# A change to a kernel

A Trainium2 kernel in Tile. Each change is traced through the code before it is run; then its result is given, and at the end why.

## The inputs

From the reference program:

~~~python
D_MODEL = 1024
BATCH = 1
SEQ = 256
DEPTH = 2
DEC_BATCH = 8
DEC_SEQ = 1
PAST_LEN = 2048
PAGE_SIZE = 128
MIX_DIM = D_MODEL
DN_DIM = MIX_DIM // 2
POOL_DIM = MIX_DIM - DN_DIM
DN_HEADS = 4
DN_HEAD_DIM = DN_DIM // DN_HEADS
QKV_DIM = 3 * DN_DIM
CONV_W = 4
CHUNK = 64
POOL_WINDOWS = (2, 4, 8, 16)
POOL_GROUPS = len(POOL_WINDOWS)
POOL_GROUP_DIM = POOL_DIM // POOL_GROUPS
POOL_BUF = max(POOL_WINDOWS) - 1
D_FF = 2816
IN_DIM = QKV_DIM + DN_DIM + 2 * DN_HEADS + POOL_DIM
DN_ALPHA = (2.0 * DEPTH) ** 0.25
DN_BETA = (8.0 * DEPTH) ** -0.25
LN_EPS = 1e-5
RMS_EPS = 1e-6
L2_EPS = 1e-6
kernel_name = "hymba_gdn_pool_macaron_deepnorm_step"
_drawn_inputs = setup_inputs
def setup_inputs(seed: int = 0) -> dict:
    key = jax.random.key(seed)
    ks = iter(jax.random.split(key, 40))
    f32 = jnp.float32
    nrm = lambda shape, scale: jax.random.normal(next(ks), shape, f32) * scale
    inp = {}
    inp['x_prompt'] = nrm((BATCH, SEQ, D_MODEL), 1.0)
    inp['x_sample'] = nrm((DEC_BATCH, DEC_SEQ, D_MODEL), 1.0)
    inp['state_delta'] = nrm((DEPTH, DEC_BATCH, DN_HEADS, DN_HEAD_DIM, DN_HEAD_DIM), 0.05)
    inp['state_conv'] = nrm((DEPTH, DEC_BATCH, CONV_W - 1, QKV_DIM), 1.0)
    inp['state_pool'] = nrm((DEPTH, DEC_BATCH, POOL_BUF, POOL_DIM), 1.0)
    inp['ln1_g'] = 1.0 + nrm((DEPTH, D_MODEL), 0.02)
    inp['ln1_b'] = nrm((DEPTH, D_MODEL), 0.02)
    inp['ffn1_w_gate'] = nrm((DEPTH, D_MODEL, D_FF), D_MODEL ** -0.5)
    inp['ffn1_w_up'] = nrm((DEPTH, D_MODEL, D_FF), D_MODEL ** -0.5)
    inp['ffn1_w_down'] = nrm((DEPTH, D_FF, D_MODEL), DN_BETA * D_FF ** -0.5)
    inp['w_in'] = nrm((DEPTH, D_MODEL, IN_DIM), D_MODEL ** -0.5)
    inp['conv_w'] = nrm((DEPTH, CONV_W, QKV_DIM), CONV_W ** -0.5)
    inp['a_log'] = jnp.log(jax.random.uniform(next(ks), (DEPTH, DN_HEADS), f32, 1.0, 16.0))
    dt = jnp.exp(jax.random.uniform(next(ks), (DEPTH, DN_HEADS), f32, math.log(1e-3), math.log(1e-1)))
    inp['dt_bias'] = dt + jnp.log(-jnp.expm1(-dt))
    inp['onorm_g'] = 1.0 + nrm((DEPTH, DN_HEAD_DIM), 0.02)
    inp['pool_w'] = nrm((DEPTH, POOL_GROUPS, POOL_GROUP_DIM, POOL_GROUP_DIM), POOL_GROUP_DIM ** -0.5)
    inp['pool_scale'] = 1.0 + nrm((DEPTH, POOL_DIM), 0.05)
    inp['w_out'] = nrm((DEPTH, MIX_DIM, D_MODEL), DN_BETA * MIX_DIM ** -0.5)
    inp['ln2_g'] = 1.0 + nrm((DEPTH, D_MODEL), 0.02)
    inp['ln2_b'] = nrm((DEPTH, D_MODEL), 0.02)
    inp['ffn2_w_gate'] = nrm((DEPTH, D_MODEL, D_FF), D_MODEL ** -0.5)
    inp['ffn2_w_up'] = nrm((DEPTH, D_MODEL, D_FF), D_MODEL ** -0.5)
    inp['ffn2_w_down'] = nrm((DEPTH, D_FF, D_MODEL), DN_BETA * D_FF ** -0.5)
    inp['ln3_g'] = 1.0 + nrm((DEPTH, D_MODEL), 0.02)
    inp['ln3_b'] = nrm((DEPTH, D_MODEL), 0.02)
    return inp
def setup_inputs(seed=0):
    import zlib
    import numpy as np
    out = dict(_drawn_inputs(seed))
    spreads = {}
    factors = {'onorm_g': 21.853, 'pool_scale': 3.8}
    for name, (base, spread) in spreads.items():
        noise = np.random.default_rng([zlib.crc32(name.encode()), seed]).standard_normal(out[name].shape)
        drawn = base * np.exp(spread * noise) if base else spread * noise
        out[name] = __import__('jax').numpy.asarray(drawn.astype(out[name].dtype))
    for name, factor in factors.items():
        out[name] = (out[name] * factor).astype(out[name].dtype)
    return out
~~~

## The kernel

This version passes the check below. Parts that the changes do not touch are left out, as marked.

~~~python
from contextlib import ExitStack, nullcontext
import numpy as np
import concourse.bass as bass
import concourse.tile as tile
from concourse import mybir
from concourse._compat import with_exitstack
F32 = mybir.dt.float32
F32R = mybir.dt.float32r
AF = mybir.ActivationFunctionType
ALU = mybir.AluOpType
AX = mybir.AxisListType
PSUM = bass.MemoryType.PSUM
P = 128
D = 1024
KD = D // P
SEQ = 256
NB = 8
T = SEQ + NB
# ... lines 19 to 26 left out
EXT = 15 + SEQ + 16 * NB
NLEV = 7
WB = 3
XB = 3
SB = 3
C_ID = 0
C_M1024 = 128
C_LE = 256
# ... lines 35 to 44 stand in the diff
S_ON = S_PS + 4
S_AL = S_ON + 1
S_DT = S_AL + 4
NSM = S_DT + 4
def constants():
    c = np.zeros((P, NCST), np.float32)
    i = np.arange(P)
    c[:, C_ID:C_ID + P] = np.eye(P)
    c[:, C_M1024:C_M1024 + P] = 1.0 / 1024.0
# ... lines 54 to 60 stand in the diff
            j = j[:, 0].reshape(-1)
            m = (i[:, None] // 2 == j[None, :] // 2) & (i[:, None] % 2 == 1)
        else:
            j = j[:, 1].reshape(-1)
            m = (i[:, None] // (2 * z) == j[None, :] // (2 * z)) & (i[:, None] % (2 * z) < z)
        c[:, C_NEG + lv * 64:C_NEG + (lv + 1) * 64] = -1.0 * m
    for g in range(4):
        w = 2 << g
        c[:, C_INV + 16 * g:C_INV + 16 * g + 16] = 1.0 / np.minimum(w, np.arange(16) + 1)
# ... lines 70 to 75 stand in the diff
    nc = tc.nc
    cpool = ctx.enter_context(tc.tile_pool(name="cpool", bufs=1))
    wpool = ctx.enter_context(tc.tile_pool(name="wpool", bufs=1))
    lpool = ctx.enter_context(tc.tile_pool(name="lpool", bufs=1))
    psm = ctx.enter_context(tc.tile_pool(name="psm", bufs=4, space=PSUM))
    psa = ctx.enter_context(tc.tile_pool(name="psa", bufs=4, space=PSUM))
    ctx.enter_context(tc.manual_schedule(engines={mybir.EngineType.PE}))
    cst = cpool.tile([P, NCST], F32, name="cst")
# ... lines 84 to 87 left out
    RH = cpool.tile([P, KD, T + 2], F32R, name="RH")
    RL = cpool.tile([P, KD, T + 2], F32R, name="RL")
# ... lines 90 to 93 left out
    def ident(n=P):
        return cst[:n, C_ID:C_ID + n]
    def behind(ins):
        return nullcontext() if ins is None else tc.issue_after(ins.ins)
    def tables(name):
        tc.keep_in_program_order(nc.scalar.preload_act_table_set(name))
    def rsqrt(r, v, t):
# ... lines 101 to 103 left out
        nc.vector.scalar_tensor_tensor(t, t, -0.5, r, ALU.mult, ALU.mult)
        nc.vector.scalar_tensor_tensor(r, t, 1.5, r, ALU.add, ALU.mult)
    def split(hi, lo, src):
        ins = nc.scalar.activation(hi, src, AF.Copy)
        nc.vector.tensor_sub(lo, src, hi.bitcast(F32))
        return ins
# ... lines 110 to 116 stand in the diff
                if self.pos == len(self.units):
                    return
                src, extra, pool_lo = self.units[self.pos]
                self.pos += 1
                raw = wpool.tile([P, 2, KD, P], F32, name="wraw", tag="wraw", bufs=3)
# ... lines 122 to 128 left out
                elif self.pos == 2:
# ... lines 130 to 133 left out
                for i in range(2):
                    x = extra + i if extra is not None and extra + i < XB else None
                    if x is not None:
                        hi = self.xp.tile([P, KD, P], F32R, name=f"xhi{x}")
                        lo = self.xp.tile([P, KD, P], F32R, name=f"xlo{x}")
                    else:
                        hi = wpool.tile([P, KD, P], F32R, name="whi", tag="whi", bufs=WB)
                        lo = wpool.tile([P, KD, P], F32R, name="wlo", tag="wlo", bufs=WB)
                    for a0, a1 in cuts:
                        h, r = hi[:, a0:a1], raw[:, i, a0:a1]
                        with behind(self.after_hi):
                            self.last_hi = nc.scalar.activation(h, r, AF.Copy)
                        if i in pool_lo:
                            nc.gpsimd.tensor_sub(lo[:, a0:a1], r, h.bitcast(F32))
                        else:
# ... lines 149 to 155 stand in the diff
                    self.ready.append((hi, lo))
        def flush(self, after):
            for low in self.deferred:
                low(after)
            self.deferred.clear()
# ... lines 161 to 164 left out
        def ahead(self, n):
            while len(self.ready) < n and self.pos < len(self.units):
# ... lines 167 to 177 left out
    W = Weights(units)
    def mm3(ps, w, k, xh, xl, first, last):
        hi, lo = w
        nc.tensor.matmul(ps, hi[:, k, :], xh, start=first, stop=False)
        nc.tensor.matmul(ps, hi[:, k, :], xl, start=False, stop=False)
        nc.tensor.matmul(ps, lo[:, k, :], xh, start=False, stop=last)
# ... lines 184 to 188 left out
    class Norm:
# ... lines 190 to 199 left out
        def columns(self):
            gv, bv = (sm[:, self.l, c:c + 8] for c in (self.c, self.c + 8))
            nc.scalar.activation(RH[:, :, T], gv, AF.Copy, scale=-1.0)
            nc.scalar.activation(RH[:, :, T + 1], bv, AF.Copy)
            nc.vector.scalar_tensor_tensor(RL[:, :, T], gv, -1.0, RH[:, :, T].bitcast(F32), ALU.mult, ALU.subtract)
            nc.vector.tensor_sub(RL[:, :, T + 1], bv, RH[:, :, T + 1].bitcast(F32))
        def shifted(self, m, eng2):
            y = X[:, m, :]
            sq = lpool.tile([P, T], F32, name="sq", tag="sq", bufs=4)
# ... lines 209 to 216 stand in the diff
                nc.gpsimd.tensor_add(self.acc1, X[:, 0, :], y)
                eng2.tensor_add(self.acc2, self.sq0, sq)
            elif m < KD - 1 or self.fold:
                nc.gpsimd.tensor_add(self.acc1, self.acc1, y)
                (eng2 if m < KD - 1 else nc.vector).tensor_add(self.acc2, self.acc2, sq)
            else:
                self.last = sq
        def set_shift(self, p, scale):
            self.shift = lpool.tile([P, T], F32, name="shift", tag="shift")
            nc.scalar.activation(self.shift, p, AF.Copy, scale=scale)
        def add_scaled(self, m, ps, scale):
# ... lines 228 to 232 left out
            nc.vector.scalar_tensor_tensor(y, y, scale, ps, ALU.mult, ALU.add)
# ... lines 234 to 238 left out
        def shift4(self):
            p = psa.tile([P, T], F32, name="pss", tag="ax")
            nc.tensor.matmul(p, cst[:, C_M1024:C_M1024 + P], self.s4, start=True, stop=True)
# ... lines 242 to 247 left out
        def before(self, m, scale):
            if m >= 4:
                nc.vector.scalar_tensor_tensor(X[:, m, :], X[:, m, :], scale, self.shift, ALU.mult, ALU.subtract)
        def centre(self):
            p = psa.tile([P, T], F32, name="psh", tag="ax")
# ... lines 253 to 259 left out
        def add(self, m, ps):
            if m == 0:
                self.columns()
            with tc.high_priority():
                nc.vector.tensor_add(X[:, m, :], ps, X[:, m, :])
                self.shifted(m, nc.vector)
        def stats(self):
            ones = cst[:, C_M1024:C_M1024 + P]
            p1 = psa.tile([P, T], F32, name="ps1", tag="ax")
            p2 = psa.tile([P, T], F32, name="ps2", tag="ax")
            nc.tensor.matmul(p1, ones, self.acc1, start=True, stop=self.fold)
            nc.tensor.matmul(p2, ones, self.acc2, start=True, stop=self.fold)
            if not self.fold:
                nc.tensor.matmul(p1, ones, X[:, KD - 1, :], start=False, stop=True)
                nc.tensor.matmul(p2, ones, self.last, start=False, stop=True)
# ... lines 275 to 277 left out
            nc.scalar.activation(self.dmu, p1, AF.Copy)
            var = lpool.tile([P, T], F32, name="var", tag="shift")
            self.var_op = nc.vector.scalar_tensor_tensor(var, p2, self.eps, m2, ALU.add, ALU.subtract)
            self.rstd = lpool.tile([P, T], F32, name="rstd", tag="rstd")
            with tc.high_priority():
                rsqrt(self.rstd, var, lpool.tile([P, T], F32, name="lnv", tag="s4"))
        def normalise(self):
# ... lines 285 to 287 left out
            for m in range(KD):
                y, h = X[:, m, :], HH[:, m, :]
                nc.vector.scalar_tensor_tensor(y, y, self.g(m), self.rstd, ALU.mult, ALU.mult)
                if m in self.on_pool:
                    nc.scalar.activation(y, y, AF.Identity, bias=self.b(m))
                    nc.scalar.activation(h, y, AF.Copy)
                    nc.gpsimd.tensor_sub(HL[:, m, :], y, h.bitcast(F32))
                else:
                    nc.scalar.activation(h, y, AF.Identity, bias=self.b(m))
                    nc.vector.scalar_tensor_tensor(HL[:, m, :], y, self.b(m), h.bitcast(F32), ALU.add, ALU.subtract)
# ... lines 298 to 301 left out
        def output(self, out):
# ... lines 303 to 306 left out
            for m in (0, 1, 2, 6, 3, 7, 4, 5):
# ... lines 308 to 312 left out
                else:
                    nc.vector.scalar_tensor_tensor(y, y, self.g(m), self.rstd, ALU.mult, ALU.mult)
                    if m > 3:
                        nc.vector.tensor_scalar(y, y, self.b(m), None, ALU.add)
# ... lines 317 to 321 left out
        def raw_product(self, w, nm):
            ps = psm.tile([P, T + 2], F32, name="p" + nm, tag="mm")
            for k in range(KD):
                mm3(ps, w, k, RH[:, k, :], RL[:, k, :], k == 0, k == KD - 1)
            return ps
        def settle(self, ps):
            c = lpool.tile([P, 2], F32, name="fc", tag="fc", bufs=4)
            nc.scalar.activation(c, ps[:, T:T + 2], AF.Copy)
            y = lpool.tile([P, T], F32, name="fa", tag="fa", bufs=2)
            nc.vector.scalar_tensor_tensor(y, self.dmu, c[:, 0:1], ps[:, 0:T], ALU.mult, ALU.add)
            nc.vector.tensor_mul(y, y, self.rstd)
            return y, c[:, 1:2]
    def ffn(src, norm, xnext):
        with tc.tile_pool(name="fp", bufs=1, reuse_waits="tile") as fp:
            gh = [fp.tile([P, T], F32R, name=f"gh{m}") for m in range(KF)]
            gl = [fp.tile([P, T], F32R, name=f"gl{m}") for m in range(KF)]
            def gate(m, y, bias, u, ubias):
# ... lines 339 to 344 left out
                else:
                    nc.scalar.activation(sg, y, AF.Silu, bias=bias)
                    nc.vector.scalar_tensor_tensor(gt, u, ubias, sg, ALU.add, ALU.mult)
                split(gh[m], gl[m], gt)
            first = 0
            if src is not None:
                g0 = src.raw_product(W.get(), "g")
                src.stats()
                W.after, W.after_hi = src.var_op, src.rh_op
# ... lines 354 to 363 left out
            for m in range(first, KF):
                W.ahead(4)
                W.after = W.after_hi = None
# ... lines 367 to 373 left out
            for m in range(KD):
                W.ahead(6 if m > 5 and xnext else 4)
                if m > 4:
                    norm.before(m, 2.0 * ALPHA)
                ps = psm.tile([P, T], F32, name="pd", tag="mm")
                for k in range(KF):
# ... lines 380 to 383 left out
                    if m == 4 and k == 10:
                        norm.shift4()
                        norm.before(m, 2.0 * ALPHA)
                norm.add_scaled(m, ps, 2.0 * ALPHA)
    def mixer(l, src, norm, xstack):
        with tc.tile_pool(name="mp", bufs=1, reuse_waits="tile") as mp:
            cw = lambda j, i: sm[:, l, S_CW + 4 * j + i:S_CW + 4 * j + i + 1]
            sc = lambda name, tag=None: mp.tile([P, 3, H], F32, name=name, tag=tag or name)
            scT = mp.tile([P, 12, 3, NB], F32, name="scT")
# ... lines 393 to 397 left out
            pre = mp.tile([P, 12, NB], F32, name="pre")
            ptmp = mp.tile([P, 12, NB], F32, name="ptmp")
            cwv = sm[:, l, S_CW:S_CW + 48].rearrange("p (j i) -> p j i", i=4)
            tap = lambda i: cwv[:, :, i:i + 1].to_broadcast([P, 12, NB])
# ... lines 402 to 408 left out
            def conv(y, j):
                c = ct[j] = mp.tile([P, T], F32, name=f"c{j}", tag=f"c{j}")[:, 0:SEQ]
                nc.scalar.activation(c, y[:, 0:SEQ], AF.Copy, scale=cw(j, 3))
                nc.scalar.activation(stg[:, j, :], y[:, SEQ - 3:T], AF.Copy)
                for d in (1, 2, 3):
                    nc.vector.scalar_tensor_tensor(c[:, d:SEQ], y[:, 0:SEQ - d], cw(j, 3 - d), c[:, d:SEQ],
                                                   ALU.mult, ALU.add)
# ... lines 416 to 428 left out
            nc.scalar.activation(wb[:, :, 0:8], wba, AF.Copy)
# ... lines 430 to 443 left out
            mp2 = m2stack.enter_context(tc.tile_pool(name="mp2", bufs=1, side="right", reuse_waits="tile"))
# ... lines 445 to 448 left out
            def v_tile(j, after):
                W.defer = j == 3
                W.ahead(2)
                W.defer = False
# ... lines 453 to 456 left out
            mh = [None] * 4 + [RH[:, k, 0:T] for k in range(4)]
            ml = [None] * 4 + [RL[:, k, 0:T] for k in range(4)]
            def p_tile(g):
# ... lines 460 to 464 left out
                nc.scalar.activation(ext[:, 15:15 + SEQ], ps[:, 0:SEQ], AF.Copy)
                smp = ext[:, 15 + SEQ:].rearrange("p (b i) -> p b i", i=16)
                nc.scalar.activation(smp[:, :, 15], ps[:, SEQ:], AF.Copy)
                nc.scalar.dma_start(out=a["o_ptail"][l, g], in_=ext[:, SEQ:])
                cur, lo = ext, 0
                for s in range(g + 1):
                    nx = mp.tile([P, EXT], F32, name="wsum", tag="wsum", bufs=2)
                    d = 1 << s
                    nc.gpsimd.tensor_add(nx[:, lo + d:], cur[:, lo + d:], cur[:, lo:EXT - d])
                    cur, lo = nx, lo + d
                pend[g] = ext, smp, cur
            def p_map(g):
                ext, smp, cur = pend[g]
# ... lines 478 to 484 stand in the diff
                                                   ALU.mult, ALU.subtract)
                    nc.vector.tensor_mul(dm[:, 0:16], cur[:, 15:31], cst[:, C_INV + 16 * g:C_INV + 16 * g + 16])
                    nc.vector.tensor_sub(dm[:, 0:16], dm[:, 0:16], ext[:, 15:31])
                py = psa.tile([P, T], F32, name="py", tag="ax")
                nc.tensor.matmul(py, pw[:, g, :], dm, start=True, stop=True)
                yp = mp.tile([P, T], F32, name="yp", tag="tmp", bufs=4)
                nc.scalar.activation(yp, py, AF.Copy, scale=sm[:, l, S_PS + g:S_PS + g + 1])
                split(mh[4 + g], ml[4 + g], yp)
            q_tile(0)
            pba = psa.tile([P, T], F32, name="pba", tag="ax")
# ... lines 495 to 499 left out
            with tc.high_priority():
                nc.scalar.activation(bar[:, :T], pba[32:40], AF.Copy)
# ... lines 502 to 506 left out
            pbt = psa.tile([P, 3, 8], F32, name="pbt", tag="ax")
            for t in range(3):
                nc.tensor.transpose(pbt[:, t, :], bar[:, t * P:(t + 1) * P], ident(8))
            with tc.high_priority():
# ... lines 511 to 516 left out
                dtb = sm[:, l, S_DT:S_DT + 4].unsqueeze(1).to_broadcast([P, 3, H])
                nc.vector.tensor_add(xa, bat[:, :, 4:8], dtb)
                nc.vector.scalar_tensor_tensor(e_, xa, -1.0, xa, ALU.mult, ALU.max)
# ... lines 520 to 527 left out
                for n in (13, 11, 9, 7, 5, 3):
                    nc.vector.scalar_tensor_tensor(p_, p_, 1.0 / n, y_, ALU.add, ALU.mult)
                nc.vector.scalar_tensor_tensor(p_, p_, 1.0, s_, ALU.add, ALU.mult)
                nc.vector.tensor_scalar_max(xa, xa, 0.0)
                nc.vector.scalar_tensor_tensor(xa, p_, 2.0, xa, ALU.mult, ALU.add)
                gg = sc("gg")
                nc.vector.tensor_mul(gg, xa, nega.unsqueeze(1).to_broadcast([P, 3, H]))
# ... lines 535 to 537 left out
                nc.scalar.activation(gp[:, 0].bitcast(F32R), gg[:, 0:2, :], AF.Copy)
                nc.vector.tensor_sub(gp[:, 1], gg[:, 0:2, :], gp[:, 0])
                ad = mp.tile([NB, 2, H, NB], F32, name="ad")
                as_ = mp.tile([NB, H], F32, name="as_")
                nc.scalar.activation(as_, gg[:NB, 2, :], AF.Exp)
                for i, v in ((0, as_), (1, beta[:NB, 2, :])):
                    nc.vector.tensor_mul(ad[:, i], v.unsqueeze(2).to_broadcast([NB, H, NB]),
                                         ident(NB).unsqueeze(1).to_broadcast([NB, H, NB]))
# ... lines 546 to 554 left out
            lemask = cst[:, C_LE:C_LE + P].unsqueeze(1).to_broadcast([P, H, P])
            with tc.high_priority():
                for t in range(2):
                    for i in range(2):
                        gm = gms[t, i] = mp2.tile([P, H, P], F32R, name="gm", tag=f"{'TU'[t]}{i}")
                        nc.vector.tensor_mul(gm, lemask, gp[:, i, t, :].unsqueeze(2).to_broadcast([P, H, P]))
            for j, (t, msk) in enumerate(((0, gto[:, 1]), (1, gto[:, 0]), (1, gto[:, 1]))):
                pd = psa.tile([P, H, P], F32, name="pdiff", tag="ax")
# ... lines 563 to 568 left out
            nc.gpsimd.tensor_mul(DT[:, :, P:2 * P], DT[:, :, P:2 * P], DT[:, :, P - 1:P].to_broadcast([P, H, P]))
# ... lines 570 to 574 left out
            ssa = mp.tile([P, 2 * H + 2 * H * NB], F32, name="ssa")
# ... lines 576 to 578 left out
            ke = [mp2.tile([P, H, P], F32, name=f"ke{b}") for b in range(2)]
            def sumsq(tiles, dst, keep, t):
                p = psa.tile([P, H, P], F32, name="psq", tag="ax")
                for h in range(H):
                    nc.tensor.transpose(p[:, h, :], tiles[h][:, t * P:(t + 1) * P], ident())
                sq = mp2.tile([P, H, P], F32, name="sq5", tag=f"sq{t}")
                nc.scalar.activation(sq, p, AF.Square)
                if keep is not None:
                    nc.scalar.activation(keep[t], p, AF.Copy)
                nc.vector.tensor_reduce(dst[:, t], sq, AX.X, ALU.add)
# ... lines 589 to 595 left out
            with tc.high_priority():
# ... lines 597 to 599 left out
            norm.centre()
            def scores(dst, rhs, h):
                p1 = psa.tile([P, 3 * P], F32, name="psc", tag="ax")
                nc.tensor.matmul(p1[:, 0:256], ck[h][:, 0:P], rhs, start=True, stop=True)
                nc.tensor.matmul(p1[:, 256:384], ck[h][:, P:2 * P], rhs[:, P:SEQ], start=True, stop=True)
                for i, sl in enumerate((slice(0, 256), slice(256, 384))):
                    nc.vector.scalar_tensor_tensor(dst[:, h, sl], p1[:, sl], wsc[:, i, h:h + 1], DT[:, h, sl],
                                                   ALU.mult, ALU.mult)
            MT = mp.tile([P, H, 3 * P], F32, name="MT")
            for h in range(H):
                with tc.high_priority():
# ... lines 611 to 613 left out
            def run(steps):
                for f in steps:
                    f()
            dec = mp.tile([P, 12, NB], F32, name="dec")
            dsq = mp.tile([P, 12, NB], F32, name="dsq")
# ... lines 619 to 646 left out
            HB = H * NB
            Ss = [None] * H
            dtile = lambda nm, n=HB: mp.tile([P, n], F32, name=nm)
            hb = lambda t: t.rearrange("p (h b) -> p h b", b=NB)
            flat = lambda t: t.rearrange("p h b -> p (h b)")
            dk, dq, dv_ = (flat(dec[:, i:i + 4]) for i in (0, 4, 8))
            ab, qk, us, o8 = dtile("ab", 2 * HB), dtile("qk"), dtile("us"), dtile("o8")
# ... lines 654 to 656 left out
            def s_load(h):
                S = Ss[h] = (mp.tile([P, NB, P], F32, name="S", tag="S", bufs=SB) if h else
                             mp2.tile([P, NB, P], F32, name="S0"))
                nc.sync.dma_start(out=S, in_=a["sdelta"][l, h])
            def decode_sums():
                nc.vector.tensor_copy(kq.rearrange("p (h c) -> p h c", h=H)[:, :, 0:2 * NB]
                                      .rearrange("p h (i b) -> p h i b", i=2),
                                      dec[:, 0:8].rearrange("p (i h) b -> p h i b", i=2))
                pa = psa.tile([P, 2 * HB], F32, name="pa", tag="ax")
                nc.tensor.matmul(pa, cst[:NB, C_ONE:C_ONE + P], ad, start=True, stop=True)
                nc.vector.tensor_copy(ab, pa)
                p = psa.tile([P, 3 * HB], F32, name="pds", tag="ax")
                nc.tensor.matmul(p, cst[:, C_ONE:C_ONE + P], dsq, start=True, stop=True)
# ... lines 670 to 673 left out
            def s_read(x):
                p = psa.tile([2 * HB, 4, P], F32, name="psk", tag="ax")
# ... lines 676 to 679 left out
                def last():
                    reads((2, 3))
                    for b in range(4):
                        own = cst[0:2 * HB, C_DG + 4 * x + b:C_DG + 4 * x + b + 1]
                        if x + b == 0:
                            nc.vector.tensor_scalar(skt, p[:, b, :], own, None, ALU.mult)
                        else:
                            nc.vector.scalar_tensor_tensor(skt, p[:, b, :], own, skt, ALU.mult, ALU.add)
                    for h in range(H):
                        s = Ss[h][:, 4 * x:4 * x + 4, :]
                        nc.gpsimd.tensor_mul(s, s, ab[:, h * NB + 4 * x:h * NB + 4 * x + 4].unsqueeze(2)
                                             .to_broadcast([P, 4, P]))
                return lambda: reads((0, 1)), last
            def s_turn():
                p = psa.tile([P, 2 * HB], F32, name="pskt", tag="ax")
                nc.tensor.transpose(p, skt, ident(2 * HB))
# ... lines 696 to 698 left out
            ust = mp.tile([P, P], F32R, name="ust")
            def stack(i, src_, dst):
                pt = parts[i].rearrange("p (h r b) -> p h r b", h=H, b=NB)
                hi = pt[:, :, 0:2, :] if i == 0 else pt[:, :, 0:3:2, :]
                nc.scalar.activation(hi.bitcast(F32R), hb(src_).unsqueeze(2).to_broadcast([P, H, 2, NB]), AF.Copy)
                nc.gpsimd.tensor_sub(pt[:, :, 2 - i, :], hb(src_), pt[:, :, 0, :])
                p = psa.tile([P, P], F32, name="pst", tag="ax")
                nc.tensor.transpose(p, parts[i], ident())
                nc.scalar.activation(dst, p, AF.Copy)
# ... lines 708 to 712 left out
            def decode_u():
                nc.gpsimd.tensor_mul(us, ab[:, 0:HB], rk8)
                nc.gpsimd.tensor_mul(us, us, sk[:, 0:HB])
                nc.gpsimd.tensor_sub(us, dv_, us)
                nc.gpsimd.tensor_mul(us, us, rk8)
                nc.gpsimd.tensor_mul(us, us, ab[:, HB:])
                nc.gpsimd.tensor_mul(o8, ab[:, 0:HB], sk[:, HB:])
                nc.gpsimd.tensor_mul(qk, qk, us)
                nc.gpsimd.tensor_add(o8, o8, qk)
            vt = [mp2.tile([P, H, P], F32, name=f"vt{b}") for b in range(2)]
            def v_turn(t):
                p = psa.tile([P, H, P], F32, name="pvt", tag="ax")
                for h in range(H):
                    nc.tensor.transpose(p[:, h, :], cv[h][:, t * P:(t + 1) * P], ident())
                nc.vector.tensor_mul(vt[t], p, irk[:, t, :].unsqueeze(2).to_broadcast([P, H, P]))
            def s_prep(h):
                R = (RH, RL)[h % 2]
                nc.gpsimd.tensor_mul(R[:, 4:8, 0:256].rearrange("p a (c n) -> p a c n", c=2),
                                     ust.bitcast(F32).unsqueeze(1).unsqueeze(1).to_broadcast([P, 4, 2, P]),
                                     cst[:, C_ST + h * NB:C_ST + (h + 1) * NB].rearrange("p (a c) -> p a c", c=2)
                                     .unsqueeze(3).to_broadcast([P, 4, 2, P]))
            def s_write(h, xs=(0, 1), after=None):
                S = Ss[h]
                for x in xs:
                    pku = psa.tile([P, 2, 256], F32, name="pku", tag="ax")
                    nc.tensor.matmul(pku, kst, (RH, RL)[h % 2][:, 4 + 2 * x:6 + 2 * x, 0:256],
                                     start=True, stop=True)
                    s4 = S[:, 4 * x:4 * x + 4].rearrange("p b c -> p (b c)")
                    with behind(after):
                        nc.vector.tensor_add(s4, s4, pku.rearrange("p a n -> p (a n)"))
                if xs[-1]:
                    nc.scalar.dma_start(out=a["o_ds"][l, h], in_=S)
            def w_pool(m):
                if m % 2 == 0:
                    W.ahead(2)
                    state["w"] = W.get()
                w = state["w"]
                ps = psm.tile([P, T], F32, name="pop", tag="mm")
                def step(k):
                    mm3(ps, w, 4 * (m % 2) + k, mh[4 + k], ml[4 + k], k == 0, k == 3)
                def add(after=None):
# ... lines 754 to 765 stand in the diff
            def halves(t, z, i):
                return half(t.rearrange("p q c -> p (q c)"), z, i)
            def pairs(t, z):
                return t.rearrange("p q (n z) -> p (q n) z", z=z)
            def masked(lv, dst, src_):
                z = 1 << lv
# ... lines 772 to 778 stand in the diff
                    d, s, m = masked(lv, n[:, 2 * i:2 * i + 2],
                                     MTv[:, 2 * x + i, 0:3:2, :].rearrange("p i (n two z) -> p i n two z", two=2,
                                                                           z=1 << lv)[:, :, :, 1, :])
                    nc.gpsimd.tensor_mul(d, s, m.unsqueeze(1).to_broadcast([P, 2, 64 >> lv, 1 << lv]))
            def level_0(x):
                p = psa.tile([P, 4, P], F32, name="pP", tag="ax")
                for i in range(4):
                    nc.tensor.transpose(p[:, i, :], MTv[:, 2 * x + i // 2, 2 * (i % 2), :], ident())
                d, s, m = masked(0, Q[x], p.rearrange("p i (n two z) -> p i n two z", two=2, z=1)[:, :, :, 0, :])
# ... lines 788 to 821 stand in the diff
            nothing = lambda: None
            for x in range(2):
                pack(1, x)
            for x in range(2):
                level_0(x)
                copy_v(1, x)
            W.flush(state["T"])
            z = z_steps(0)
            run(z[0:5])
            decode_conv()
            for x in range(2):
                pack(2, x)
# ... lines 834 to 840 stand in the diff
                r0, r1 = reads or (nothing, nothing)
# ... lines 842 to 851 stand in the diff
            for lv in range(1, NLEV - 1):
# ... lines 853 to 897 stand in the diff
            with tc.high_priority():
                nc.scalar.activation(ub[1], p, AF.Copy)
            msr, fr = dtile("msr", 2 * H + HB), dtile("fr", 2 * H + HB)
            mst, fst = (t[:, 0:2 * H].rearrange("p (t h) -> p t h", t=2) for t in (msr, fr))
            osd = dtile("osd")
            nc.gpsimd.tensor_mul(osd, o8, o8)
            p = psa.tile([P, HB], F32, name="pod", tag="ax")
            nc.tensor.matmul(p, cst[:, C_ONE:C_ONE + P], osd, start=True, stop=True)
# ... lines 906 to 913 stand in the diff
                for h in range(H):
                    if b == 0:
                        nc.tensor.matmul(po[:, h, :], DT[:, h, 0:128], ub[0][:, h, :], start=True, stop=True)
                    else:
                        nc.tensor.matmul(po[:, h, :], DT[:, h, 128:256], ub[0][:, h, :], start=True, stop=False)
                        nc.tensor.matmul(po[:, h, :], DT[:, h, 256:384], ub[1][:, h, :], start=False, stop=True)
                pos.append(po)
                with tc.high_priority():
                    sq = mp2.tile([P, H, P], F32, name="osq", tag=f"sq{b}")
                    nc.scalar.activation(sq, po, AF.Square)
                    nc.vector.tensor_reduce(mst[:, b, :], sq, AX.X, ALU.add)
            with tc.high_priority():
                nc.vector.scalar_tensor_tensor(mst, mst, 1.0 / P, state["qe"], ALU.mult, ALU.add)
                rsqrt(fr, msr, dtile("ft", 2 * H + HB))
                for h in range(H):
# ... lines 929 to 936 stand in the diff
            uw = mp.tile([P, 2, H, P], F32, name="uw", tag="MT")
            for b in range(2):
                nc.vector.tensor_mul(uw[:, b], ub[b], state["wend"][:, b, :].unsqueeze(2).to_broadcast([P, H, P]))
            p = psa.tile([P, H, P], F32, name="psf", tag="ax")
            for h in range(H):
                for b in range(2):
# ... lines 943 to 950 stand in the diff
                nc.vector.scalar_tensor_tensor(yo[:, :, SEQ:], hb(o8), og, zs[:, :, SEQ:], ALU.mult, ALU.mult)
            lo = []
            for h in range(H):
                mh[h] = mp.tile([P, T], F32R, name=f"mh{h}", tag=f"c{h + 8}")
                ml[h] = mp.tile([P, T], F32R, name=f"ml{h}", tag=f"c{h + 4}")
                po = psa.tile([P, SEQ], F32, name="poT", tag="ax")
                for t in range(2):
                    nc.tensor.transpose(po[:, t * P:(t + 1) * P], on[t][:, h, :], ident())
                with tc.high_priority():
                    with behind(lo[0] if h > 1 else None):
# ... lines 961 to 972 stand in the diff
                if m < 4:
                    W.ahead(6)
                if m % 2 == 0:
                    w = W.get()
# ... lines 977 to 986 stand in the diff
    W.load(1, [lambda: x_in(0), lambda: x_in(2), lambda: [x_in(4), x_in(6)]])
    hi1 = W.last_hi
    W.load(1)
    def constants_in():
        nc.sync.dma_start(out=sm, in_=a["small"])
        nc.sync.dma_start(out=cst, in_=a["cst"])
        nc.scalar.activation(onr, cst[:, C_M1024:C_M1024 + P], AF.Copy)
        nc.scalar.activation(gto, cst[:, C_ONE:C_ONE + 2 * P].rearrange("p (i n) -> p i n", i=2), AF.Copy)
# ... lines 995 to 999 left out
    W.xp = xstack.enter_context(tc.tile_pool(name="xp", bufs=1, side="right", reuse_waits="tile"))
# ... lines 1001 to 1011 left out
_OUTS = [
# ... lines 1013 to 1015 left out
    ("o_cst", (DEPTH, P, 12, 2, NB)),
    ("o_ptail", (DEPTH, 4, P, EXT - SEQ)),
    ("o_ds", (DEPTH, 4, P, NB, P)),
]
def kernel(**inputs):
    import concourse.bacc as bacc
    from concourse.bass_utils import run_bass_kernel_spmd as run
    i = {k: np.asarray(v) for k, v in inputs.items()}
    L = DEPTH
    arr = {}
    arr["xT"] = np.concatenate([i["x_prompt"][0], i["x_sample"][:, 0]], axis=0).T
    for n, s in (("f1", "ffn1"), ("f2", "ffn2")):
        gu = np.stack([i[f"{s}_w_gate"], i[f"{s}_w_up"]], axis=1).reshape(L, 2, KD, P, KF, P)
# ... lines 1029 to 1033 left out
    qp = np.stack([qp[0], qp[1][:, :, ::-1]], axis=3).reshape(L, D, 1024)
    cols = np.concatenate([w[:, :, 512:1024], qp, w[:, :, 1024:1536], w[:, :, 1536:2048]], axis=2)
# ... lines 1036 to 1039 left out
    def kqv(x):
        x = np.concatenate([x[..., 512:1024], x[..., 0:512], x[..., 1024:1536]], axis=-1)
        return x.reshape(x.shape[:-1] + (12, P))
    cw = kqv(i["conv_w"]).transpose(0, 3, 2, 1).reshape(L, P, 48)
    ln = np.stack([i["ln1_g"], i["ln1_b"], i["ln2_g"], i["ln2_b"], i["ln3_g"], i["ln3_b"]], axis=1)
# ... lines 1045 to 1047 left out
    al = np.broadcast_to(i["a_log"][:, None, :], (L, P, 4))
    dt = np.broadcast_to(i["dt_bias"][:, None, :], (L, P, 4))
    arr["small"] = np.concatenate([cw, ln, ps, onrm, al, dt], axis=2).transpose(1, 0, 2)
    arr["cst"] = constants()
    arr["sconv"] = kqv(i["state_conv"]).transpose(0, 4, 3, 2, 1)
    sp = i["state_pool"].reshape(L, NB, 15, 4, P).transpose(0, 3, 4, 1, 2)
    arr["spool"] = np.concatenate([sp, np.zeros(sp.shape[:-1] + (1,), sp.dtype)], axis=-1).reshape(L, 4, P, NB * 16)
# ... lines 1055 to 1058 left out
    for name, x in arr.items():
        x = np.ascontiguousarray(x)
# ... lines 1061 to 1066 left out
    r = run(nc, [arrays], core_ids=[0])
    o = {name: r.results[0]["out_" + name] for name, _ in _OUTS}
    y = o["o_y"].T
    yp = np.ascontiguousarray(y[:SEQ])[None]
    ys = np.ascontiguousarray(y[SEQ:])[:, None]
    dp = np.ascontiguousarray(o["o_dp"].transpose(0, 2, 1, 3))[:, None]
    def chan(x):
        x = np.concatenate([x[..., 4:8, :], x[..., 0:4, :], x[..., 8:12, :]], axis=-2)
        return x.reshape(x.shape[:-2] + (12 * P,))
    ct = chan(o["o_ctail"].transpose(0, 3, 2, 1))
    cst = chan(o["o_cst"].transpose(0, 4, 3, 2, 1))
    cp = np.ascontiguousarray(ct[:, 0:3])[:, None]
    cs = np.ascontiguousarray(np.concatenate([cst, ct[:, 3:][:, :, None]], axis=2))
    pt = o["o_ptail"]
    pp = pt[..., 0:15].transpose(0, 3, 1, 2).reshape(L, 15, 4 * P)
    pp = np.ascontiguousarray(pp)[:, None]
    ps_ = pt[..., 15:].reshape(L, 4, P, NB, 16)[..., 1:].transpose(0, 3, 4, 1, 2)
    ps_ = np.ascontiguousarray(ps_.reshape(L, NB, 15, 4 * P))
    dsm = np.ascontiguousarray(o["o_ds"].transpose(0, 3, 1, 2, 4))
    return yp, ys, dp, cp, pp, dsm, cs, ps_
~~~

## The check

Each version is built for the chip and then run in the instruction-level simulator with its race detector on. The run must end, and the outputs must be finite and agree with the reference within bounds. A version can fail by a data race, a semaphore race, a deadlock, NaN or inf, wrong values, a read of memory that it has not written, or a refusal by the build. The simulator fills memory that was never written with NaN and refuses most reads of bytes that still belong to an earlier tile. Tile gives a tile its slot at its first write; tiles of one tag take their slots in the order in which the code first writes them, while other ready work may be reordered; a deadlock over slots is found when the kernel is built.

## Change 1, to the kernel above

~~~diff
--- before.py
+++ after.py
@@ -35,10 +35,11 @@
 C_ONE = 384
 C_GT = 512
 C_NEG = 640
-C_INV = C_NEG + (NLEV - 1) * 64
+C_INV = C_NEG + NLEV * 64
 C_ST = C_INV + 64
 C_DG = C_ST + H * NB
-NCST = C_DG + NB
+C_HF = C_DG + NB
+NCST = C_HF + 2
 S_CW = 0
 S_LN = 48
 S_PS = S_LN + 48
@@ -54,7 +55,7 @@
     c[:, C_LE:C_LE + P] = i[:, None] <= i[None, :]
     c[:, C_ONE:C_ONE + P] = 1.0
     c[:, C_GT:C_GT + P] = i[:, None] > i[None, :]
-    for lv in range(NLEV - 1):
+    for lv in range(NLEV):
         z = 1 << lv
         j = i.reshape(-1, 2, z)
         if lv == 0:
@@ -70,6 +71,7 @@
     for j in range(H * NB):
         c[32 * (j // NB) + j % NB + NB * np.arange(3), C_ST + j] = 1.0
     c[:, C_DG:C_DG + NB] = i[:, None] % NB == np.arange(NB)[None, :]
+    c[:, C_HF:C_HF + 2] = i[:, None] // 64 == np.arange(2)[None, :]
     return c
 @with_exitstack
 def trunk(ctx: ExitStack, tc: tile.TileContext, a: dict):
@@ -110,7 +112,7 @@
     class Weights:
         def __init__(self, units):
             self.units, self.pos, self.ready, self.xp = units, 0, [], None
-            self.defer, self.deferred = False, []
+            self.defer, self.defer_unit, self.deferred = False, None, []
             self.after = self.after_hi = None
         def load(self, n=1, between=None):
             for _ in range(n):
@@ -149,7 +151,7 @@
                             def low(after, l=lo[:, a0:a1], r=r, h=h):
                                 with behind(after):
                                     nc.vector.tensor_sub(l, r, h.bitcast(F32))
-                            if self.defer and i == 1:
+                            if self.pos == self.defer_unit or self.defer and i == 1:
                                 self.deferred.append(low)
                             else:
                                 low(self.after)
@@ -209,8 +211,8 @@
             nc.scalar.activation(sq, y, AF.Square)
             if self.fold:
                 self.rh_op = nc.scalar.activation(RH[:, m, 0:T], y, AF.Copy, scale=self.g(m))
-                nc.vector.scalar_tensor_tensor(RL[:, m, 0:T], y, self.g(m), RH[:, m, 0:T].bitcast(F32),
-                                               ALU.mult, ALU.subtract)
+                self.rl_op = nc.vector.scalar_tensor_tensor(RL[:, m, 0:T], y, self.g(m), RH[:, m, 0:T].bitcast(F32),
+                                                            ALU.mult, ALU.subtract)
             if m == 0:
                 self.sq0 = sq
             elif m == 1:
@@ -478,7 +480,7 @@
                 wd = 2 << g
                 dm = mp.tile([P, T], F32, name="dm", tag="tmp", bufs=4)
                 csm = cur[:, 15 + SEQ:].rearrange("p (b i) -> p b i", i=16)
-                with tc.high_priority():
+                with tc.high_priority() if g < 3 else nullcontext():
                     nc.vector.scalar_tensor_tensor(dm[:, 16:SEQ], cur[:, 31:15 + SEQ], 1.0 / wd, ext[:, 31:15 + SEQ],
                                                    ALU.mult, ALU.subtract)
                     nc.vector.scalar_tensor_tensor(dm[:, SEQ:], csm[:, :, 15], 1.0 / wd, smp[:, :, 15],
@@ -754,12 +756,14 @@
                     with behind(after):
                         nc.vector.scalar_tensor_tensor(X[:, m, :], X[:, m, :], ALPHA, ps, ALU.mult, ALU.add)
                 steps = [lambda k=k: step(k) for k in range(4)]
-                return steps + [add] if m < 6 else (steps, add)
+                return steps + [add] if m < 5 else (steps, add)
             for h in range(H):
                 s_load(h)
             MTv = MT.rearrange("p h (a c) -> p h a c", a=3)
             quad = lambda nm, n: [mp2.tile([P, 4, n], F32, name=f"{nm}{x}", tag=f"{nm}{x}") for x in (0, 1)]
-            U, Tm, Q, V = quad("U", P), quad("T", P), quad("Q", 64), quad("V", 64)
+            U, Tm, V = quad("U", P), quad("T", P), quad("V", 64)
+            QW = [mp2.tile([P, 2, 4, 64], F32, name=f"QW{x}", tag=f"Q{x}") for x in (0, 1)]
+            Q, W2 = ([t[:, i] for t in QW] for i in (0, 1))
             N = [[None] * NLEV, [None] * NLEV]
             def half(t, z, i):
                 return t.rearrange("p (n two z) -> p n two z", two=2, z=z)[:, :, i, :]
@@ -772,7 +776,7 @@
                 msk = cst[:, C_NEG + 64 * lv:C_NEG + 64 * lv + 64].rearrange("p (n z) -> p n z", z=z)
                 return dst.rearrange("p i (n z) -> p i n z", z=z), src_, msk
             def pack(lv, x):
-                if lv >= NLEV - 1:
+                if lv >= NLEV:
                     return
                 n = N[x][lv] = mp2.tile([P, 4, 64], F32, name="N", tag=f"N{x}", bufs=2)
                 for i in range(2):
@@ -788,34 +792,39 @@
                 with tc.high_priority():
                     nc.vector.tensor_mul(d, s, m.unsqueeze(1).to_broadcast([P, 4, 64, 1]))
                     state["T"] = nc.vector.tensor_add(halves(Tm[x], 1, 0), pairs(Q[x], 1), halves(Tm[x], 1, 0))
+            def two(t, i):
+                return t[:, 2 * i:2 * i + 2, :].rearrange("p q c -> p (q c)")
             def level_p(lv, x):
-                last = lv == NLEV - 1
-                p = psa.tile([P if last else 64, 4, 64], F32, name="pP", tag="ax")
-                for i in range(4):
-                    mt = MTv[:, 2 * x + i // 2, 2 * (i % 2), :] if last else N[x][lv][:, i, :]
-                    nc.tensor.matmul(p[:, i, :], mt, half(Tm[x][:, i, :], 1 << lv, 0), start=True, stop=True)
+                p = psa.tile([P, 4, 64], F32, name="pP", tag="ax")
+                for i in range(2):
+                    nc.tensor.matmul(two(p, i), two(N[x][lv], i), halves(Tm[x][:, 2 * i:2 * i + 2, :], 1 << lv, 0),
+                                     start=True, stop=True)
+                hf = cst[:, C_HF:C_HF + 2].unsqueeze(1).unsqueeze(3).to_broadcast([P, 2, 2, 64])
+                by2 = lambda t: t.rearrange("p (i j) c -> p i j c", j=2)
                 with tc.high_priority():
-                    if last:
-                        nc.vector.tensor_copy(Q[x][64:P], p[64:P])
-                    else:
-                        nc.vector.tensor_copy(Q[x][0:64], p)
+                    nc.vector.tensor_mul(by2(Q[x]), by2(p), hf)
             def level_r(lv, x):
                 p = psa.tile([P, 4, 64], F32, name="pR", tag="ax")
-                for i in range(4):
-                    nc.tensor.matmul(p[:, i, :], U[x][0:64, i, :], Q[x][0:64, i, :], start=True, stop=True)
+                for i in range(2):
+                    nc.tensor.matmul(two(p, i), two(W2[x], i), two(Q[x], i), start=True, stop=True)
                 z = 1 << lv
                 with tc.high_priority():
                     nc.vector.tensor_add(halves(Tm[x], z, 0), pairs(p, z), halves(Tm[x], z, 0))
             def copy_v(lv, x):
                 with tc.high_priority():
                     nc.scalar.activation(pairs(V[x], 1 << lv), halves(Tm[x], 1 << lv, 1), AF.Copy)
-            def turn(lv, x):
-                n = 64 if lv < NLEV - 1 else P
-                p = psa.tile([n, 4, P], F32, name="pUt", tag="ax")
+            def turn(x):
+                p = psa.tile([P, 4, 64], F32, name="pUt", tag="ax")
+                for i in range(2):
+                    nc.tensor.transpose(two(p, i), two(V[x], i), ident())
+                with tc.high_priority():
+                    nc.scalar.activation(W2[x], p, AF.Copy)
+            def turn_all(x):
+                p = psa.tile([P, 4, P], F32, name="pUt", tag="ax")
                 for i in range(4):
-                    nc.tensor.transpose(p[:, i, :], V[x][:, i, :] if n == 64 else Tm[x][:, i, :], ident())
+                    nc.tensor.transpose(p[:, i, :], Tm[x][:, i, :], ident())
                 with tc.high_priority():
-                    nc.scalar.activation(U[x][0:n], p, AF.Copy)
+                    nc.scalar.activation(U[x], p, AF.Copy)
             idb = ident().unsqueeze(1).to_broadcast([P, 4, P])
             for x in range(2):
                 nc.scalar.activation(Tm[x], idb, AF.Copy)
@@ -834,7 +843,7 @@
             norm.less_shift(state["dsq"])
             for x in range(2):
                 level_p(1, x)
-                turn(1, x)
+                turn(x)
                 run(z[5 + 2 * x:7 + 2 * x])
             def z_level(j, first, reads, last):
                 z = z_steps(j)
@@ -842,10 +851,15 @@
                 return [first, *z[0:2]], [*z[2:4], r0, z[4]], [z[5], r1, z[6]], [z[7], last]
             def q_level():
                 q, w, v = q_steps(), w_pool(0), w_pool(1)
-                return [q[0], *w[0:2]], [*w[2:], q[1], q[2]], [q[3], *v[0:2], q[4]], [q[5], *v[2:], q[6], decode_u]
+                return ([q[0], *w[0:2]], [*w[2:], q[1], q[2], decode_u], [q[3], *v[0:2], q[4]],
+                        [q[5], *v[2:], stack_u, q[6]])
+            def stack_u():
+                stack(1, us, ust)
+                s_prep(0)
+                s_prep(1)
             def w_level():
                 w, v = w_pool(2), w_pool(3)
-                return w[0:2], [*w[2:], lambda: stack(1, us, ust)], [*v[0:2], lambda: v_turn(0)], v[2:]
+                return w[0:2], w[2:], [*v[0:2], lambda: v_turn(0)], [lambda: (s_write(0), s_prep(2)), *v[2:]]
             fillers = [lambda: z_level(1, decode_sums, s_read(0), nothing),
                        lambda: z_level(2, lambda: stack(0, dk, kst), s_read(1), nothing),
                        lambda: z_level(3, s_turn, None, norms), q_level, w_level]
@@ -853,45 +867,47 @@
                 steps = fillers[lv - 1]()
                 for x in range(2):
                     level_r(lv, x)
-                    if lv < NLEV - 2:
-                        copy_v(lv + 1, x)
+                    copy_v(lv + 1, x)
                     run(steps[x])
                 for x in range(2):
                     pack(lv + 2, x)
                 for x in range(2):
                     level_p(lv + 1, x)
-                    turn(lv + 1, x)
+                    turn(x)
+                    if lv == NLEV - 2:
+                        turn_all(x)
                     run(steps[2 + x])
             for x in range(2):
-                p = psa.tile([64, 4, 64], F32, name="pU", tag="ax")
-                for i in range(4):
-                    nc.tensor.matmul(p[:, i, :], Q[x][64:P, i, :], U[x][64:P, i, 64:P], start=True, stop=True)
-                with tc.high_priority():
-                    nc.vector.tensor_sub(U[x][0:64, :, 64:P], U[x][0:64, :, 64:P], p)
+                for j in range(2):
+                    p = psa.tile([64, 2, 64], F32, name="pU", tag="ax")
+                    sl = slice(64 * j, 64 * j + 64)
+                    for i in range(2):
+                        nc.tensor.matmul(p[:, i, :], Q[x][sl, 2 * i + j, :], two(W2[x], i)[sl, 64:P],
+                                         start=True, stop=True)
+                    u = U[x][0:64].rearrange("p (i j) t -> p i j t", j=2)[:, :, j, 64:P]
+                    with tc.high_priority():
+                        nc.vector.tensor_add(u, p, u)
             v_turn(1)
             Ub = lambda h, b: U[h // 2][:, 2 * (h % 2) + b, :]
-            s_prep(0)
-            s_prep(1)
             ub = [mp2.tile([P, H, P], F32, name=f"ub{b}", tag=f"Q{b}") for b in range(2)]
             on = [mp2.tile([P, H, P], F32, name=f"on{b}", tag=f"T{b}") for b in range(2)]
             w4 = w_pool(4)
             run(w4[0:2])
+            s_write(1)
+            s_prep(3)
             p = psa.tile([P, H, P], F32, name="pu1", tag="ax")
             for h in range(H):
                 nc.tensor.matmul(p[:, h, :], Ub(h, 0), vt[0][:, h, :], start=True, stop=True)
             with tc.high_priority():
                 nc.scalar.activation(ub[0], p, AF.Copy)
             run(w4[2:])
-            w5 = w_pool(5)
-            run(w5[0:2])
+            s_write(2)
             p = psa.tile([P, H, P], F32, name="pmu", tag="ax")
             for h in range(H):
                 nc.tensor.matmul(p[:, h, :], MT[:, h, 128:256], ub[0][:, h, :], start=True, stop=True)
             with tc.high_priority():
                 nc.vector.tensor_sub(vt[1], vt[1], p)
-            s_write(0)
-            s_prep(2)
-            run(w5[2:])
+            s_write(3)
             p = psa.tile([P, H, P], F32, name="pu2", tag="ax")
             for h in range(H):
                 nc.tensor.matmul(p[:, h, :], Ub(h, 1), vt[1][:, h, :], start=True, stop=True)
@@ -906,8 +922,6 @@
             md = msr[:, 2 * H:]
             nc.vector.tensor_scalar_mul(md, ssd[:, HB:], RMS_EPS * P)
             nc.vector.scalar_tensor_tensor(md, p, 1.0 / P, md, ALU.mult, ALU.add)
-            s_write(1)
-            s_prep(3)
             pos = []
             for b in range(2):
                 po = psa.tile([P, H, P], F32, name="po", tag="ax")
@@ -929,8 +943,11 @@
                     nc.scalar.activation(on[0][:, h, :], pos[0][:, h, :], AF.Copy, scale=fst[:, 0, h:h + 1])
                 last_on = nc.vector.tensor_mul(on[1], pos[1], fst[:, 1, :].unsqueeze(2).to_broadcast([P, H, P]))
                 nc.vector.tensor_mul(o8, o8, fr[:, 2 * H:])
+            w5, w5_add = w_pool(5)
             w6, w6_add = w_pool(6)
             w7, w7_add = w_pool(7)
+            run(w5)
+            w5_add(last_on)
             run(w6)
             w6_add(last_on)
             sf = mp2.tile([P, H, P], F32, name="sf", tag="vt0")
@@ -943,8 +960,6 @@
                     nc.tensor.matmul(p[:, h, :], ke[b][:, h, :], uw[:, b, h, :], start=b == 0, stop=b == 1)
             nc.scalar.activation(sf, p, AF.Copy)
             nc.scalar.dma_start(out=a["o_dp"][l], in_=sf)
-            s_write(2, (0,), last_on)
-            run(w7)
             yo = mp.tile([P, H, T], F32, name="yo", tag="DT")
             og = sm[:, l, S_ON:S_ON + 1]
             with tc.high_priority():
@@ -961,12 +976,12 @@
                         nc.vector.scalar_tensor_tensor(yo[:, h, :SEQ], po, og, zs[:, h, :SEQ], ALU.mult, ALU.mult)
                     W.after_hi = nc.scalar.activation(mh[h], yo[:, h, :], AF.Copy)
                     lo.append((nc.gpsimd if h == 1 else nc.vector).tensor_sub(ml[h], yo[:, h, :], mh[h].bitcast(F32)))
-            s_write(2, (1,), lo[-1])
-            s_write(3, (0,), lo[-1])
+            run(w7)
             w7_add(lo[-1])
             m2stack.close()
             W.xp = xstack.enter_context(tc.tile_pool(name="xp", bufs=1, side="right", reuse_waits="tile"))
             w = None
+            W.defer_unit = W.pos + 3
             for m in range(KD):
                 with tc.high_priority():
                     W.ahead(4)
@@ -977,10 +992,9 @@
                 ps = psm.tile([P, T], F32, name="pout", tag="mm")
                 for k in range(4):
                     mm3(ps, w, 4 * (m % 2) + k, mh[k], ml[k], k == 0, k == 3)
-                if m == 0:
-                    s_write(3, (1,), lo[-1])
                 norm.add(m, ps)
-            W.after_hi = None
+            W.flush(norm.rl_op)
+            W.defer_unit = W.after_hi = None
     tables("silu_and_others")
     x_in = lambda m: nc.sync.dma_start(out=X[:, m:m + 2, :],
                                        in_=a["xT"][m * P:(m + 2) * P, :].rearrange("(m p) t -> p m t", p=P))
~~~

### Trace

1. Hunks in order.
- Constants: `C_NEG` gains a seventh level; `C_HF` adds two columns, 1 on partitions 0-63 or 64-127.
- `Weights`: `defer_unit` defers the low halves of one unit.
- `shifted` keeps `rl_op`; `p_map` drops priority for g=3.
- `w_pool` returns `add` separately from m=5.
- `Q` and `W2` share a tile `QW` [P,2,4,64], tag `Q{x}`.
- `pack` runs for lv=6, tag `N{x}`, bufs 2.
- `level_p`, `level_r` and `turn` work on pairs of blocks; `turn_all` is new.
- `stack_u`, `s_prep` and `s_write` move earlier.
- The `pU` stage becomes two PSUM tiles per x, tag `ax`, with add for subtract.
- `w5` and `w7` move later; `defer_unit = W.pos + 3`, flush after the output loop.

2. Mask and `pack` at lv=6. With z=64, `j[:, 1]` is 64..127 and the mask is -1 on rows 0-63, 0 below. In `pack`, n=1 and `[:, :, :, 1, :]` picks columns 64..127, shape [P,2,1,64]. So N6 holds -MT[0:64, 64:128] above zeros. Slots: `pack(lv + 2)` reuses the slot of N[lv], read by `level_p(lv)` one trip earlier. At lv=4 N6 takes N4's slot; at lv=5 `pack(7)` returns.

3. `level_p`. `two(N, i)` is [128,128], columns (j, c). The rhs is [P, 2n, z], 128 elements, ordered (j', n, z). The output [(j,c), (j',c')] lands as `p[:, 2i+j', c']`. Useful parts have j=j'. `hf[p, j']` is 1 when p//64 = j', so Q[:, 2i+j, :] keeps block j's product on partitions 64j..64j+63 and zeros elsewhere. All 128 partitions are written, so the zero factors meet finite values. Both matmuls use start=True in one bank on disjoint columns. The Trainium skill, "PSUM — Partial Sum Buffer", states this clears bits, not data; nothing accumulates here. The multiply has one PSUM input and one SBUF input.

4. `turn` and `level_r`. The transpose of `two(V, i)` gives W2[(j,c), i, r] = V[r, 2i+j, c], 128×128 fp32. `level_r` forms the sum over (j,c) of V[r,2i+j,c]·Q[(j,c),(j',c')]. Block-diagonal Q leaves V_j'·Q_j', the old `U[0:64]^T Q[0:64]` for block 2i+j'. The output layout [P,4,64] matches `pairs(p, z)`. Order per x: `level_r(lv)` reads W2 and Q, then `copy_v(lv+1)`, `level_p(lv+1)`, `turn`. W2 is first written by `turn(x)` before the loop, ahead of `level_r(1)`.

5. Last level, values. Call the diagonal 64-blocks of Tm A and B, and C = MT[0:64, 64:128]. Old code: Q[64:P] = C^T·A, then U[0:64, 64:P] -= (C^T A)^T · B^T, with U[64:P, 64:P] = B^T. New code: Q6 = -C^T·A, since N6 is zero on rows 64-127. `copy_v(6)` copies Tm columns 64..127, so `two(W2, i)[(j,c), r]` = Tm[r, 64+c]; columns r=64..127 give B^T for block 2i+j on `sl`. The product is -(C^T A)^T B^T, and `tensor_add` restores the sign. `u` selects blocks j and 2+j, shape [64,2,64], matching p. `turn_all` writes the whole of U first, from Tm after `level_r(5)`.

6. `pU` banks. j=0 reads partitions 0-63, j=1 reads 64-127: different row tiles. The Trainium skill, "TensorE: Matmul & The Clock Gate", ties the row tile to the operands' start partition; lhsT and rhs both start at 64j. Each j has its own `pU` tile, hence its own bank, and both matmuls of one tile share `sl`. Each tile is freed by its `tensor_add`.

7. U tags. `gm` uses `U0`, `U1`, `T0`, `T1`; U's first write moving to `turn_all` only delays its claim. `ub` takes tag `Q{b}` after the `pU` matmuls, QW's last readers. QW is 2048 bytes per partition, equal to `ub`, so the tag keeps its size. `cst` grows by 66×4 = 264 bytes.

8. `s_prep` overwrites `R[:, 4:8, 0:256]`. Do live readers remain? `mh[4+k]`, `ml[4+k]` are `RH/RL[:, 0:4]`, so `w_pool` reads a disjoint range. The bodies of `z_steps` and `q_steps`, where other readers of `RH[:, 4:8]` could stand, are left out. `stack_u` now precedes `q[6]`; `decode_u` follows `q[2]`. Of its inputs, `ab` is written by `decode_sums` at lv=1; the writers of `sk` (after `s_turn`, lv=3) and of `rk8`, `qk` are not printed.

9. Order of state updates. RH: prep(0), write(0), prep(2), write(2). RL: prep(1), write(1), prep(3), write(3). Each prep follows the write that consumes the previous one, and Tile tracks the overwrite. `kst` comes at lv=2, `ust` in `stack_u`. The scaling of S by `ab` ends at lv=2. `s_write` with `xs=(0,1)` stores once per head. S uses three `S` slots plus `S0`, with no reuse among the four heads.

10. `psm` slots, tag `mm`, four. `w_pool(5)`, (6), (7) declare their `psm` tiles; a slot comes at the first matmul. w0-w4 are freed by their own `add`. w5 and w6 wait for adds behind `last_on`, which depends on `psa` work issued earlier. w7's add is behind `lo[-1]`, whose `poT` transposes precede `run(w7)`. At most w5, w6, w7 and `pout` m=0 are live: four.

11. Weight capture. `w = state["w"]` is bound at the call: w5 binds w4's pair, then `w_pool(6)` fetches the next. Its `W.ahead(2)` now traces before `run(w5)`. With WB=3, w4/5's pair, w6/7's pair and one more fit three slots; a fourth write waits for w5's matmuls. Its `hi` copy sits on ScalarE; w5's matmuls need only `mh[4..7]`, written long before, so they complete without that queue. The matching `lo` waits on the same release. No cycle appears.

12. Deferred unit. Can `W.get()` hand out a pair whose `lo` is unwritten? The loop makes four gets (m=0,2,4,6), two units' worth. `self.pos` is incremented before the test, so the deferred unit is the third loaded from this point. Even with `ready` empty, the gets use only the first two. `ahead(6)` holds at most six pairs with two gets done, so the third unit is loadable and the loads stay near it. Flush traces its subtracts before the next `ffn` gets it. The raw tile has three slots, and the deferred unit holds one of them until the flush's subtracts, which leaves two for later loads. `rl_op` exists when `norm.fold` holds; `src.rh_op` in `ffn` relies on the same branch, and the construction of the mixer's norm is left out. The deferred `wlo` or `xlo` write waits behind `rl_op` of m=7, which needs only `pout` products on earlier pairs; which units use `xp` is left out.

13. Removed `s_write` calls took `behind(last_on)` and `behind(lo[-1])` edges, which set order only; data dependencies remain tracked.

14. Weighing. The paired levels and the last level reproduce the old algebra, PSUM banks stay separate, and slot counts close. The riskiest new access is the row-tiled `pU` matmul, closed by `p = psa.tile([64, 2, 64], ...)` inside the j loop. Residual risk lies in the unprinted `q_steps` and in `wlo` slot order under deferral. The version is expected to pass.

Verdict before the run: it passes the check (chance of passing: 72 in 100).

### Result

The version passed the check.

## Why change 1 passed

A near version failed with a data race:

~~~text
PsumBankConflict: PSUM bank conflict (core 0): PE WRITE(pU_3842) and the earlier PE WRITE(pU_3842) both use PSUM bank 5, partitions 0-31, and nothing orders them: the earlier instruction is PE instruction #2288 and engine PE is only synchronized with PE instructions through #2275. PSUM collision: two Tensor Engine matmuls from different row tiles (stationary operands at SBUF partitions 0 and 64, tiling mode 64x64) write the same PSUM bank quadrant (partitions 0-63 and 0-63) without ordering. The PE array runs different row tiles of one tiling mode concurrently; on trn2 this is NRT error 1004 (PSUM_COLLISION) at 4 or more fp32 columns per matmul and silently wrong sums at 1-2 columns.
[cut]
~~~

From that version to this one:

~~~diff
--- before.py
+++ after.py
@@ -879,10 +879,13 @@
                     run(steps[2 + x])
             for x in range(2):
-                p = psa.tile([64, 4, 64], F32, name="pU", tag="ax")
-                for i in range(4):
-                    sl = slice(64 * (i % 2), 64 * (i % 2) + 64)
-                    nc.tensor.matmul(p[:, i, :], Q[x][sl, i, :], two(W2[x], i // 2)[sl, 64:P], start=True, stop=True)
-                with tc.high_priority():
-                    nc.vector.tensor_add(U[x][0:64, :, 64:P], p, U[x][0:64, :, 64:P])
+                for j in range(2):
+                    p = psa.tile([64, 2, 64], F32, name="pU", tag="ax")
+                    sl = slice(64 * j, 64 * j + 64)
+                    for i in range(2):
+                        nc.tensor.matmul(p[:, i, :], Q[x][sl, 2 * i + j, :], two(W2[x], i)[sl, 64:P],
+                                         start=True, stop=True)
+                    u = U[x][0:64].rearrange("p (i j) t -> p i j t", j=2)[:, :, j, 64:P]
+                    with tc.high_priority():
+                        nc.vector.tensor_add(u, p, u)
             v_turn(1)
             Ub = lambda h, b: U[h // 2][:, 2 * (h % 2) + b, :]
~~~

The riskiest place is the last `pU` stage. The pairing in `level_p` leaves block 2i+j of `Q` on partitions 64j to 64j+63, so the four matmuls take operands at partition 0 or 64, while every output starts at PSUM partition 0.

The rule is stated in the Trainium skill, "PSUM — Partial Sum Buffer", and the message agrees with it. Two TensorE writes from different row tiles of one tiling mode into one bank quadrant, with nothing ordering them, collide: error 1004 at 4 or more fp32 columns. Each matmul here writes 64.

The near version had one `[64, 4, 64]` tile, 1024 bytes per partition in one bank, with `sl = slice(64 * (i % 2), ...)` alternating the row tile. The message names `pU_3842` twice, with operands at partitions 0 and 64. The pair is likely two neighbouring `i`. Disjoint columns did not protect them.

This version puts `p = psa.tile([64, 2, 64], ...)` inside `for j in range(2)`, with `sl` fixed by `j`. Each row tile has its own tile and bank, and a slot is reused only after its `tensor_add`.

The kernel before the change also used one `pU` tile. There all four matmuls read `Q[x][64:P]`, a single row tile. On a chip: not run.

The trace in hindsight. Step 6 decided it: one `pU` tile per row tile.

Step 11 is false in "need only `mh[4..7]`". `mm3` also reads `ml[4..7]` and the pair's `hi` and `lo`, and needs an `mm` slot and earlier TensorE work.

Step 12 is false in "holds at most six pairs". A unit adds two pairs, so six, less one get, reloads to seven. The total is at most nine pairs. Step 12 is also false in "needs only `pout` products": `rl_op` of m=7 reads `X[:, 7, :]`, which `w7_add` updates first, and `RH[:, 7, 0:T]`, which the ScalarE copy `rh_op` writes.

Step 8 rested on left-out lines: `q_steps`, `z_steps` and the writers of `sk`, `rk8`, `qk`. Step 12 rested on the body of `ahead`, the mixer norm's `fold` and the `xp` units. The simulator pass settles those doubts, for the simulator only; the `wlo` slot order was settled when the kernel was built.

To carry over. When a change moves matmul operands to different start partitions, such as 0 and 64, while the outputs keep the same PSUM partitions, check that each row tile writes its own PSUM tile. Disjoint columns of one bank do not separate them.
